# A change to a kernel

A Trainium2 kernel in raw Bass. Each change is traced through the code before it is run; then its result is given, and at the end why.

## The inputs

From the reference program:

~~~python
D_MODEL = 1024
BATCH = 1
SEQ = 1024
DEPTH = 1
DEC_BATCH = 8
DEC_SEQ = 8
PAST_LEN = 2048
PAGE_SIZE = 128
HEAD_DIM = 64
MLA_HEADS = 8
MLA_Q_RANK = 256
MLA_KV_RANK = 128
MLA_NOPE = 64
MLA_ROPE = 32
MLA_V = 64
DIL_HEADS = 8
DIL_PAIRS = ((128, 1), (512, 4), (2048, 16))
MAX_WINDOW = 2048
D_MIX = MLA_HEADS * MLA_V + DIL_HEADS * HEAD_DIM
IN_COLS = MLA_Q_RANK + MLA_KV_RANK + MLA_ROPE + 3 * DIL_HEADS * HEAD_DIM
D_FF = 2816
CONV_W = 3
ROPE_THETA = 10000.0
EPS = 1e-6
Q_BLOCK = 128
NEG = -1e30
MLA_SCALE = (MLA_NOPE + MLA_ROPE) ** -0.5
DIL_SCALE = HEAD_DIM ** -0.5
kernel_name = "hymba_mla_dilated_swa_convffn_step"
_drawn_inputs = setup_inputs
def setup_inputs(seed: int = 0) -> dict:
    key = jax.random.key(seed)
    ks = jax.random.split(key, 32)
    f32 = jnp.float32
    def nrm(k, shape, scale):
        return jax.random.normal(k, shape, f32) * scale
    def gain(k, shape):
        return 1.0 + 0.05 * jax.random.normal(k, shape, f32)
    n_pages = PAST_LEN // PAGE_SIZE
    n_pool = (DEC_BATCH * n_pages * 5) // 4
    w_buf = min(MAX_WINDOW, PAST_LEN)
    page_table = jax.random.permutation(ks[0], n_pool)[:DEC_BATCH * n_pages].reshape(DEC_BATCH, n_pages).astype(jnp.int32)
    return {
        "x_prompt": nrm(ks[1], (BATCH, SEQ, D_MODEL), 1.0),
        "x_sample": nrm(ks[2], (DEC_BATCH, DEC_SEQ, D_MODEL), 1.0),
        "cache_kv_latent": nrm(ks[3], (DEPTH, n_pool, PAGE_SIZE, MLA_KV_RANK), 1.0),
        "cache_k_rope": nrm(ks[4], (DEPTH, n_pool, PAGE_SIZE, MLA_ROPE), 1.0),
        "state_win_k": nrm(ks[5], (DEPTH, DEC_BATCH, w_buf, DIL_HEADS, HEAD_DIM), 1.0),
        "state_win_v": nrm(ks[6], (DEPTH, DEC_BATCH, w_buf, DIL_HEADS, HEAD_DIM), 1.0),
        "state_ffn_conv": nrm(ks[7], (DEPTH, DEC_BATCH, CONV_W - 1, D_FF), 1.0),
        "page_table": page_table,
        "g_attn": gain(ks[8], (DEPTH, D_MODEL)),
        "w_in": nrm(ks[9], (DEPTH, D_MODEL, IN_COLS), D_MODEL ** -0.5),
        "g_q_a": gain(ks[10], (DEPTH, MLA_Q_RANK)),
        "w_q_b": nrm(ks[11], (DEPTH, MLA_Q_RANK, MLA_HEADS * (MLA_NOPE + MLA_ROPE)), MLA_Q_RANK ** -0.5),
        "g_kv_a": gain(ks[12], (DEPTH, MLA_KV_RANK)),
        "w_uk": nrm(ks[13], (DEPTH, MLA_KV_RANK, MLA_HEADS * MLA_NOPE), MLA_KV_RANK ** -0.5),
        "w_uv": nrm(ks[14], (DEPTH, MLA_KV_RANK, MLA_HEADS * MLA_V), MLA_KV_RANK ** -0.5),
        "w_out": nrm(ks[15], (DEPTH, D_MIX, D_MODEL), D_MIX ** -0.5),
        "g_ffn": gain(ks[16], (DEPTH, D_MODEL)),
        "w_gate": nrm(ks[17], (DEPTH, D_MODEL, D_FF), D_MODEL ** -0.5),
        "w_up": nrm(ks[18], (DEPTH, D_MODEL, D_FF), D_MODEL ** -0.5),
        "conv_w": nrm(ks[19], (DEPTH, CONV_W, D_FF), CONV_W ** -0.5),
        "conv_b": nrm(ks[20], (DEPTH, D_FF), 0.01),
        "w_down": nrm(ks[21], (DEPTH, D_FF, D_MODEL), D_FF ** -0.5),
        "g_final": gain(ks[22], (D_MODEL,)),
    }
def setup_inputs(seed=0):
    import zlib
    import numpy as np
    out = dict(_drawn_inputs(seed))
    spreads = {}
    factors = {'cache_k_rope': 3.695, 'g_q_a': 8.0, 'conv_b': 8.0}
    for name, (base, spread) in spreads.items():
        noise = np.random.default_rng([zlib.crc32(name.encode()), seed]).standard_normal(out[name].shape)
        drawn = base * np.exp(spread * noise) if base else spread * noise
        out[name] = __import__('jax').numpy.asarray(drawn.astype(out[name].dtype))
    for name, factor in factors.items():
        out[name] = (out[name] * factor).astype(out[name].dtype)
    return out
~~~

## The kernel

This version passes the check below. Parts that the changes do not touch are left out, as marked.

~~~python
import concourse.bass as bass
from concourse import mybir
from contextlib import ExitStack
import numpy as np
F32 = mybir.dt.float32
F32R = mybir.dt.float32r
I32 = mybir.dt.int32
ALU = mybir.AluOpType
ACT = mybir.ActivationFunctionType
AX = mybir.AxisListType
P = 128
D_MODEL = 1024
SEQ = 1024
DEC_B = 8
DEC_T = 8
PAST = 2048
# ... lines 17 to 26 left out
EPS = 1e-6
NEG = -1e30
HUGE = 3e38
# ... lines 30 to 33 left out
PT = SEQ // P
NT = PT + 1
NS = DEC_B * DEC_T
TOK = SEQ + NS
KC = D_MODEL // P
HW = HEADS * HD
PAGES = PAST // PAGE
PAIRS = HEADS // 2
# ... lines 42 to 44 left out
GROUPS = ((0, G0), (G0, HW), (G0 + HW, HW), (G0 + 2 * HW, HW))
# ... lines 46 to 94 left out
    last = False
    def __init__(self, n, half, odd):
        self.n, self.half, self.odd = n, half, odd
        self.first = isinstance(n, int) and n == 0
        self.second = isinstance(n, int) and n == 1
# ... lines 100 to 102 left out
    def of(n):
        step = Step(n, n // 2, n % 2)
        if n:
            step.back = Step.of(n - 1)
        return step
def staged(eng, prep, main, count=NT, lead=None):
    turns = (count - 2) // 2
    if lead is None:
        prep(Step.of(0))
        prep(Step.of(1))
    else:
        lead()
    main(Step.of(0))
    with eng.Fori(0, turns) as it:
        for u in range(2):
            here = Step(it * 2 + (1 + u), it + u, (1 + u) % 2)
            ahead = Step(it * 2 + (2 + u), it + 1, u)
            ahead.back = here
            prep(ahead)
            main(here)
    for n in range(2 * turns + 1, count):
        here, ahead = Step.of(n), Step.of(n + 1)
        here.last = n == count - 1
        if not here.last:
            ahead.last = n + 1 == count - 1
            prep(ahead)
        main(here)
def project(nc, sem, io):
    ctx = ExitStack()
    with ctx:
        sb = lambda n, s, d=F32: ctx.enter_context(nc.sbuf_tensor(n, s, d))
        ps = lambda n, s: ctx.enter_context(nc.psum_tensor(n, s, F32))
# ... lines 135 to 162 left out
        xms, xrs, cms, crs, half, eps = (st[:, a:b] for a, b in ((0, 1), (1, 2), (2, 4), (4, 6), (6, 8), (8, 10)))
        zp = [ps(f"zp{g}", [P, 512]) for g in range(4)]
        xp = [ps(f"xp{i}", [P, 4, P]) for i in range(2)]
        cp = ps("cp", [P, 1024])
        S = {n: sem(n) for n in (
            "p_const wload0 wload1 wload2 wload3 xload0 xload1 rload0 rload1 w_hi w_lo p_half x_ms x_eps x_rs xn_ok xT_ps xT_hi xT_lo "
            "z0_ps z1_ps z2_ps z3_ps c_ms c_eps c_rs cn_ok cT_ps cT_hi cT_lo kr_a kr_ok d_a dq_ok dk_ok dv_ok "
            "q_ps q_nope q_a q_ok kv_ps k_nope k_rope v_ok "
            "o_c o_kr o_dq o_dk o_dv o_q o_k o_v sink").split()}
        wi = io["w_in"].rearrange("(k p) n -> p k n", p=P)
        loads = []
        for g, (c0, n) in enumerate(GROUPS):
# ... lines 175 to 193 left out
        block = ctx.enter_context(nc.Block())
# ... lines 195 to 263 left out
        def _(pool):
            nc.gpsimd.memset(half, -0.5).then_inc(S["p_half"], 1)
            nc.gpsimd.memset(eps, EPS).then_inc(S["p_half"], 1)
            pool.wait_ge(S["p_half"], 2)
            def rows_root(t):
                pool.wait_ge(S["x_ms"], t.n + 1)
                nc.gpsimd.tensor_tensor(xms, xms, eps[:, 0:1], ALU.add).then_inc(S["x_eps"], 1)
                pool.wait_ge(S["x_eps"], t.n + 1)
                nc.gpsimd.tensor_tensor(xrs, xms, half[:, 0:1], ALU.pow).then_inc(S["x_rs"], 1)
            def main(t):
                pool.wait_ge(S["c_ms"], t.n + 1)
                nc.gpsimd.tensor_tensor(cms, cms, eps, ALU.add).then_inc(S["c_eps"], 1)
                pool.wait_ge(S["c_eps"], t.n + 1)
                nc.gpsimd.tensor_tensor(crs, cms, half, ALU.pow).then_inc(S["c_rs"], 1)
                if not ends(t):
                    rows_root(t.after_next())
            def lead():
                rows_root(Step.of(0))
                rows_root(Step.of(1))
            staged(pool, lambda t: None, main, lead=lead)
# ... lines 284 to 340 left out
            def lead():
                square(Step.of(0))
                weights(0, 4)
                prep(Step.of(0))
                weights(4, 8)
                square(Step.of(1))
                prep(Step.of(1))
                weights(8, len(loads))
# ... lines 349 to 413 left out
            def lead():
                normalize(Step.of(0))
                weights(0, 4)
                prep(Step.of(0))
                weights(4, 8)
                normalize(Step.of(1))
                prep(Step.of(1))
                weights(8, len(loads))
# ... lines 422 to 434 left out
            def product(out, terms, done):
                n = len(terms) * 3
                i = 0
                for lh, ll, rh, rl in terms:
                    for a, b in ((lh, rh), (lh, rl), (ll, rh)):
                        last = nc.tensor.matmul(out, a, b, start=(i == 0), stop=(i == n - 1))
                        i += 1
                if done:
                    last.then_inc(S[done], 1)
# ... lines 444 to 479 left out
        self.banks = [ps(f"{tag}_bank{i}", [P, 512]) for i in range(count)]
        self.S = {n: sem(f"{tag}_{n}") for n in ("bank_ps", "bank_hi", "bank_d", "bank_a")}
        self.use, self.by, self.free, self.high = {}, [], {}, {}
# ... lines 483 to 485 left out
        self.by = [e for e, _ in used["tensor"]]
        self.use = {e: u for u, e in enumerate(self.by)}
        self.high = {e: n + 1 for n, e in enumerate(e for e, kind in used["scalar"] if kind == "hd")}
# ... lines 489 to 508 left out
        self.nc, self.io, self.kind, self.ring = nc, io, kind, ring
# ... lines 510 to 530 left out
        self.S = {n: sem(t(n)) for n in (
            "table q_in0 q_in1 k_in0 k_in1 v_in k_lo k_ok v_hi v_lo neg_go exp recip norm o_ps o_a o_d o_out0 o_out1 sink").split()}
# ... lines 533 to 598 left out
        for e, _ in E:
# ... lines 600 to 606 left out
        S, io, nc = self.S, self.io, self.nc
# ... lines 608 to 637 left out
    def gpsimd(self, pool, e):
        S, nc = self.S, self.nc
        if e[0] == "over":
            k = e[1]
            s = k % PT
            w = (s + 1) * P
            pool.wait_ge(S["recip"], k + 1)
            for h in range(2):
                p = self.pr[:, k % 2, h, 0:w]
                nc.gpsimd.tensor_scalar(p, p, self.rden[:, k % 2, h:h + 1], 1.0, ALU.mult, ALU.mult)\
                    .then_inc(S["norm"], 1)
        elif e[0] == "split_v":
            n = e[1]
            pool.wait_ge(S["v_in"], 16 * n + 16)
            if n >= 2:
                pool.wait_ge(S["o_ps"], (n - 1) * PT)
            vh, vl = self.vh[n % 2], self.vl[n % 2]
            nc.gpsimd.tensor_scalar(vh[:], self.vn[:], 1.0, 1.0, ALU.mult, ALU.mult).then_inc(S["v_hi"], 1)
            pool.wait_ge(S["v_hi"], n + 1)
            nc.gpsimd.tensor_tensor(vl[:], self.vn[:], vh[:].bitcast(F32), ALU.subtract).then_inc(S["v_lo"], 1)
    def scalar(self, act, e):
        S, R, nc = self.S, self.ring.S, self.nc
# ... lines 660 to 703 left out
        S, R, nc = self.S, self.ring.S, self.nc
# ... lines 705 to 756 left out
        S, R, nc = self.S, self.ring.S, self.nc
# ... lines 758 to 813 left out
class LatentSide:
    def __init__(self, nc, sem, sb, ps, io, prompt):
        self.nc, self.io = nc, io
# ... lines 817 to 847 left out
        self.S = {n: sem("m_" + n) for n in (
            "pages const q_in w_in new_in c_new0 c_new1 c_new2 qn_ok q3_h q3_l w_h w_l rw3_h rw3_l pre_h "
            "r3_h r3_l c_hi cs neg_go turn_go exp recip stored").split()}
# ... lines 851 to 899 left out
    def half(self, b):
        return slice(b % 2 * NS, b % 2 * NS + NS)
    def sync(self, sp, e):
        S, io = self.S, self.io
# ... lines 904 to 942 left out
        S, nc = self.S, self.nc
# ... lines 944 to 977 left out
        S, R, nc = self.S, self.ring.S, self.nc
# ... lines 979 to 1045 left out
    def vector(self, dve, e):
        S, R, nc = self.S, self.ring.S, self.nc
# ... lines 1048 to 1073 left out
        elif k in ("s", "s_new"):
# ... lines 1075 to 1077 left out
            if k == "s":
                src, tab, cols = bank[rows, :], self.zero[rows, 0:512], slice(512 * h, 512 * h + 512)
            else:
                src, tab, cols = bank[rows, 0:DEC_T], self.fresh[rows, :], slice(PAST, PAST + DEC_T)
# ... lines 1082 to 1087 left out
            low, at = HUGE, 0
            if k == "s":
                self.ring.done(dve, ("s", e[1] - 1) if h else ("s_new", b))
                low, at = self.st[rows, h:h + 1], h + 1
# ... lines 1092 to 1114 left out
    def tensor(self, pe, e):
        S, R, nc = self.S, self.ring.S, self.nc
        k = e[0]
        def product(out, terms):
            for i, (a, b) in enumerate(terms):
                last = nc.tensor.matmul(out, a, b, start=(i == 0), stop=(i == len(terms) - 1))
            return last
# ... lines 1122 to 1189 left out
        elif k in ("p", "p_new"):
# ... lines 1191 to 1195 left out
            if k == "p":
                for j in range(8):
                    at = (8 * e[2] + j) * P
# ... lines 1199 to 1217 left out
        elif k == "final":
            self.ring.done(pe, ("fold", DEC_B - 1))
            pe.wait_ge(S["w_l"], 1)
            for h in range(HEADS):
                cols = slice(h // 2 * P, h // 2 * P + P)
# ... lines 1223 to 1256 left out
def latent_attention(nc, sem, io):
    with ExitStack() as ctx:
        sb = lambda n, s, d=F32: ctx.enter_context(nc.sbuf_tensor(n, s, d))
        ps = lambda n, s: ctx.enter_context(nc.psum_tensor(n, s, F32))
# ... lines 1261 to 1266 left out
        block = ctx.enter_context(nc.Block())
        @block.sync
        def _(sp):
            for i, e in turns["sync"]:
                sides[i].sync(sp, e)
            for side in sides:
                side.sync_end(sp)
        @block.gpsimd
        def _(pool):
            for i, e in turns["gpsimd"]:
                sides[i].gpsimd(pool, e)
        @block.scalar
        def _(act):
            for i, e in turns["scalar"]:
                sides[i].scalar(act, e)
        @block.vector
        def _(dve):
            for i, e in turns["vector"]:
                sides[i].vector(dve, e)
        @block.tensor
        def _(pe):
            for i, e in turns["tensor"]:
                sides[i].tensor(pe, e)
class WindowSide:
    def __init__(self, nc, sem, sb, ps, io, prompt):
        self.nc, self.io = nc, io
# ... lines 1293 to 1310 left out
        self.SC, self.O = (ps(f"w_{n}_ps", [P, 512]) for n in "so")
        self.S = {n: sem("w_" + n) for n in (
            "const q_in k_in0 k_in1 k_in2 k_new0 k_new1 k_new2 v_in0 v_in1 v_new0 v_new1 pads neg_go turn_go "
            "qb s_ps s_free exp recip v_hi v_ok o_ps o_ok stored").split()}
        self.plan()
    KEYS = ((96, 96, 96, 96), (96 + DEC_T, 96, 96, 96), (P, P, P, P))
    AT = (0, 384, 776)
# ... lines 1318 to 1349 left out
    def half(self, b):
# ... lines 1351 to 1362 left out
        S, io = self.S, self.io
# ... lines 1364 to 1385 left out
    def gpsimd(self, pool, e):
        S, nc = self.S, self.nc
        if e[0] == "setup":
            for a in (*self.qb_h, *self.qb_l):
                nc.gpsimd.memset(a[:].bitcast(F32), 0.0).then_inc(S["pads"], 1)
        elif e[0] == "v_split":
            m = e[1]
            b, u = divmod(m, 3)
            pool.wait_ge(S[f"v_in{m % 2}"], 16 * (m // 2) + 16)
            if u == 1:
                pool.wait_ge(S[f"v_new{m % 2}"], 16 * len([x for x in range(m + 1) if x % 3 == 1 and x % 2 == m % 2]))
            if m >= 2:
                pool.wait_ge(S["o_ps"], m - 1)
            v, hi, lo = self.v[m % 2], self.v_h[m % 2], self.v_l[m % 2]
            parts = ([(FAR_ROWS, 0, 4)], [(FAR_ROWS + DEC_T, 0, 1), (FAR_ROWS, 1, 4)], [(P, 0, 4)])[u]
            for n, t0, t1 in parts:
                nc.gpsimd.tensor_scalar(hi[0:n, t0:t1], v[0:n, t0:t1], 1.0, 1.0, ALU.mult, ALU.mult).then_inc(S["v_hi"], 1)
            pool.wait_ge(S["v_hi"], m + 1 + (m + 2) // 3)
            for n, t0, t1 in parts:
                last = nc.gpsimd.tensor_tensor(lo[0:n, t0:t1], v[0:n, t0:t1], hi[0:n, t0:t1].bitcast(F32), ALU.subtract)
            last.then_inc(S["v_ok"], 1)
    def scalar(self, act, e):
        S, R, nc = self.S, self.ring.S, self.nc
# ... lines 1409 to 1411 left out
        elif e[0] == "q_block":
# ... lines 1413 to 1418 left out
            for qb, qT in ((self.qb_h[b % 2], self.qT_h), (self.qb_l[b % 2], self.qT_l)):
                block = qb[:, b % 2 * NS:].rearrange("p (i n) -> p i n", i=PAIRS)
# ... lines 1421 to 1447 left out
    def vector(self, dve, e):
        S, R, nc = self.S, self.ring.S, self.nc
# ... lines 1450 to 1459 left out
        elif e[0] == "score":
# ... lines 1461 to 1466 left out
            cols = slice(self.AT[u], self.AT[u] + w)
# ... lines 1468 to 1501 left out
    def tensor(self, pe, e):
        S, R, nc = self.S, self.ring.S, self.nc
# ... lines 1504 to 1510 left out
        elif e[0] == "k_turn":
# ... lines 1512 to 1518 left out
            at = 0
# ... lines 1520 to 1539 left out
        elif e[0] == "p_turn":
# ... lines 1541 to 1544 left out
            for t in range((8, 4)[i]):
                u = 2 if i else t // 4
                at = self.AT[u] + sum(self.KEYS[u][:t % 4])
# ... lines 1548 to 1570 left out
def dilated_attention(nc, sem, io):
    with ExitStack() as ctx:
        sb = lambda n, s, d=F32: ctx.enter_context(nc.sbuf_tensor(n, s, d))
        ps = lambda n, s: ctx.enter_context(nc.psum_tensor(n, s, F32))
        ring = Ring(nc, sem, ps, "l", 5)
        prompt = PromptSide(nc, sem, sb, ps, io, 1, ring)
        sample = WindowSide(nc, sem, sb, ps, io, prompt)
# ... lines 1578 to 1580 left out
        block = ctx.enter_context(nc.Block())
        @block.sync
        def _(sp):
            for i, e in turns["sync"]:
                sides[i].sync(sp, e)
            for side in sides:
                side.sync_end(sp)
        @block.gpsimd
        def _(pool):
            for i, e in turns["gpsimd"]:
                sides[i].gpsimd(pool, e)
        @block.scalar
        def _(act):
            for i, e in turns["scalar"]:
                sides[i].scalar(act, e)
        @block.vector
        def _(dve):
            for i, e in turns["vector"]:
                sides[i].vector(dve, e)
        @block.tensor
# ... lines 1601 to 1649 stand in the diff
            def main(t):
                pool.wait_ge(S["ms"], t.n + 1)
# ... lines 1652 to 1667 stand in the diff
                    act.wait_ge(S["x_ps"], t.n * 2)
# ... lines 1669 to 1674 stand in the diff
                    act.wait_ge(S["x_ps"], t.n * 2 + (i + 1))
                    n = P if not t.last else NS
# ... lines 1677 to 1693 stand in the diff
                    dve.wait_ge(S["x_in"], 32)
                    dve.wait_ge(S["const"], 16)
                    dve.wait_ge(S["pad"], 1)
                dve.wait_ge(S["m_ps"], t.n + 1)
                h = acc[:, bass.ds(t.n, 1), :].rearrange("p a d -> p (a d)")
                nc.vector.tensor_tensor(h, mp[t.odd][:], h, ALU.add).then_inc(S["h_ok"], 1)
                dve.wait_ge(S["rs"], t.n + 1)
                nc.vector.scalar_tensor_tensor(out=hn, in0=h, scalar=rs, in1=g[:], op0=ALU.mult,
                                               op1=ALU.mult).then_inc(S["hn_ok"], 1)
                if not ends(t):
                    split(t.after_next())
                for i in range(2):
                    dve.wait_ge(S["x_hi"], t.n * 2 + (i + 1))
                    n = P if not t.last else NS
                    cols = bass.ds(t.n * P, n)
                    nc.vector.tensor_tensor(hT_l[:, 4 * i:4 * i + 4, cols], xp[i][:, :, 0:n],
                                            hT_h[:, 4 * i:4 * i + 4, cols].bitcast(F32),
# ... lines 1711 to 1738 stand in the diff
                        pe.wait_ge(S["x_lo"], t.n * 2 - (1 - i))
# ... lines 1740 to 1747 stand in the diff
    LASTS = (DEC_B + 1) * (CONV_W - 1)
# ... lines 1749 to 1785 stand in the diff
            with eng.Fori(1, ITER - 1) as i:
# ... lines 1787 to 1794 stand in the diff
                    sp.wait_ge(S[n + "_lo"], f)
                sp.dma_start(w_raw[n][:], wsrc[n][:, :, bass.ds(f * P, P)]).then_inc(S[n + "_in"], 16)
            def load_d(i, start=False):
                if not start:
# ... lines 1799 to 1805 stand in the diff
            sp.dma_start(rows[taps:taps + CONV_W, :], io["conv_w"]).then_inc(S["rows"], 16)
            sp.dma_start(rows[taps + CONV_W:COEF, :], io["conv_b"]).then_inc(S["rows"], 16)
            def body(i, start=False):
                load("g", i * 2 + 1)
                load("u", i * 2 + 1)
                load_d(i, start)
                load("g", i * 2 + 2)
                load("u", i * 2 + 2)
# ... lines 1814 to 1817 left out
            def tail(i):
                for t in range(NT):
                    sp.wait_ge(S["y_ok"], t + 1)
                    dst, n = (io["y_prompt"][t * P:(t + 1) * P, :], P) if t < PT else (io["y_sample"], NS)
                    sp.dma_start(dst, (gc, sg)[t % 2][0:n, 0:D_MODEL]).then_inc(S[f"out{t % 2}"], 16)
                sp.wait_ge(S["last_ev"], (FC + 3) // 4)
                sp.dma_start(io["p_ffn_conv"], rows[0:CONV_W - 1, :]).then_inc(S["out"], 16)
                sp.dma_start(io["s_ffn_conv"], rows[CONV_W - 1:LASTS, :]).then_inc(S["out"], 16)
                for n, k in (("out", 2), ("out0", (NT + 1) // 2), ("out1", NT // 2)):
# ... lines 1827 to 1843 stand in the diff
            def move(i):
                n = (PAST - DEC_T) // MOVES
                for src, dst in (("state_win_k", "s_win_k"), ("state_win_v", "s_win_v")):
                    pool.dma_start(io[dst][:, bass.ds(i * n, n), :], io[src][:, bass.ds(i * n + DEC_T, n), :])\
                        .then_inc(io["moved"], 16)
            def body(i):
                split("g", i * 2 + 1)
                split("u", i * 2 + 1)
                split_d(i)
                move(i)
# ... lines 1854 to 1861 stand in the diff
                split("u", i * 2 + 1)
                split_d(i)
            def tail(i):
                for t in range(NT):
                    pool.wait_ge(S["ms"], t + 1)
                    nc.gpsimd.tensor_tensor(ms[t], ms[t], eps, ALU.add).then_inc(S["eps"], 1)
# ... lines 1868 to 1875 stand in the diff
            def chunk(i, c, more, down):
                f = i * 2 + c
# ... lines 1878 to 1880 left out
                act.wait_ge(S["g_ps"], f + 1)
# ... lines 1882 to 1884 left out
                nc.scalar.activation(gc[:, 0:MAIN], gp[:, 0:MAIN], ACT.Identity, scale=w2, bias=b).then_inc(S["sink"], 1)
# ... lines 1886 to 1891 left out
                nc.scalar.copy(l[:, 0:CONV_W - 1], gsp[:, SAMPLE - CONV_W + 1:SAMPLE]).then_inc(S["sink"], 1)
# ... lines 1893 to 1898 left out
                if not start:
                    act.wait_ge(S["a_lo"], f)
                nc.scalar.activation(sg[:], gc[:], ACT.Silu).then_inc(S["silu"], 1)
                if more:
                    act.wait_ge(S["u_ps"], f + 1)
                    high("u", f + 1)
# ... lines 1905 to 1907 left out
                nc.scalar.copy(a_hi[:, c, 0:TOK], sg[:]).then_inc(S["a_hi"], 1)
                if c == 0:
# ... lines 1910 to 1917 stand in the diff
                chunk(0, 0, True, False)
# ... lines 1919 to 1925 left out
            def tail(i):
                for t in range(NT):
# ... lines 1928 to 1930 left out
                    nc.scalar.activation((gc, sg)[t % 2][:, 0:D_MODEL], acc[:, t, :], ACT.Square, scale=D_MODEL ** -0.5,
                                         accum_out=ms[t]).then_inc(S["ms"], 1)
                for q in range((FC + 3) // 4):
                    n = min(4, FC - 4 * q)
                    act.wait_ge(S["last_ps"], q + 1)
                    src = (gp, gp, up, up)[q % 4][:, (q % 2) * 512:(q % 2) * 512 + n * P]
# ... lines 1937 to 1944 stand in the diff
                        n = i * DT + (2 * t + h - DT + 1)
                        dve.wait_ge(S["d_ps"], n)
                        a = acc[:, t, h * 512:(h + 1) * 512]
                        nc.vector.tensor_tensor(a, dp[h][:], a, ALU.add).then_inc(S["d_add"], 1)
                    yield t
            def chunk(i, c, down):
# ... lines 1951 to 1975 left out
                nc.vector.tensor_tensor(sg[:, 0:MAIN], up[:, 0:MAIN], sg[:, 0:MAIN], ALU.mult).then_inc(S["mul"], 1)
                dve.wait_ge(S["a_hi"], f + 1)
                nc.vector.tensor_tensor(a_lo[:, c, 0:TOK], sg[:], a_hi[:, c, 0:TOK].bitcast(F32), ALU.subtract)\
                    .then_inc(S["a_lo"], 1)
# ... lines 1980 to 1984 left out
            def tail(i):
                def last(t):
                    dve.wait_ge(S["rs"], t + 1)
                    nc.vector.scalar_tensor_tensor(out=(gc, sg)[t % 2][:, 0:D_MODEL], in0=acc[:, t, :], scalar=rs[t],
# ... lines 1989 to 1991 left out
                        last(t - 1)
# ... lines 1993 to 2000 stand in the diff
                if not (isinstance(f, int) and f == 0):
                    pe.wait_ge(S[free], f)
                    if n == "g":
                        pe.wait_ge(S["copied"], f)
                for k in range(KC):
                    for i, (w, x) in enumerate(((w_hi, hT_h), (w_hi, hT_l), (w_lo, hT_h))):
                        s, e = k == 0 and i == 0, k == KC - 1 and i == 2
                        for c0, c1 in ((0, 512), (512, MAIN)):
# ... lines 2009 to 2014 stand in the diff
                for t in range(NT):
                    for h in range(2):
# ... lines 2017 to 2019 left out
                        for c in range(2):
                            for j, (a, w) in enumerate(((a_hi, d_hi), (a_hi, d_lo), (a_lo, d_hi))):
                                last = nc.tensor.matmul(dp[h][:], a[:, c, t * P:(t + 1) * P],
                                                        w[:, c, h * 512:(h + 1) * 512], start=(c == 0 and j == 0),
# ... lines 2024 to 2038 stand in the diff
            def body(i):
                product("g", i * 2)
                product("u", i * 2)
                down(i)
                product("g", i * 2 + 1)
                product("u", i * 2 + 1)
            def tail(i):
                down(i)
                for q in range((FC + 3) // 4):
# ... lines 2048 to 2050 left out
                    for j in range(n):
                        dst = (gp, gp, up, up)[q % 4][0:LASTS, (q % 2) * 512 + j * P:(q % 2) * 512 + (j + 1) * P]
                        last = nc.tensor.transpose(dst, lasts[:, 4 * q + j, :], ident[:])
                    last.then_inc(S["last_ps"], 1)
            first(0)
            body(1)
# ... lines 2057 to 2072 stand in the diff
                    used.append(own.enter_context(nc.semaphore(name)))
                    return used[-1]
                phase(nc, sem, io)
# ... lines 2076 to 2114 left out
    arrays, io = {}, {}
# ... lines 2116 to 2119 left out
        io[name] = ap.rearrange(_VIEWS[name]) if name in _VIEWS else ap
    for name, shape in _OUTS:
        ap = nc.dram_tensor(f"out_{name}", shape, F32, kind="ExternalOutput").ap()
        io[name] = ap.rearrange(_VIEWS[name])
    for name, shape in _SCRATCH.items():
        io[name] = nc.dram_tensor(f"scratch_{name}", shape, F32, kind="Internal").ap()
# ... lines 2126 to 2128 left out
~~~

## The check

Each version is built for the chip and then run in the instruction-level simulator with its race detector on. The run must end, and the outputs must be finite and agree with the reference within bounds. A version can fail by a data race, a semaphore race, a deadlock, NaN or inf, wrong values, a read of memory that it has not written, or a refusal by the build. The simulator fills memory that was never written with NaN and refuses most reads of bytes that still belong to an earlier tile.

## Change 1, to the kernel above

~~~diff
--- before.py
+++ after.py
@@ -1601,49 +1601,47 @@
         def _(pe):
             for i, e in turns["tensor"]:
                 sides[i].tensor(pe, e)
-def output_projection(nc, sem, io):
-    acc, hT_h, hT_l = io["acc"], io["hT_h"], io["hT_l"]
-    ctx = ExitStack()
-    with ctx:
+def output_projection(nc, sem, io, banks, ahead):
+    acc, hT_h, hT_l, wide, turn = io["acc"], io["hT_h"], io["hT_l"], banks["wide"], banks["turn"]
+    with ExitStack() as ctx:
         sb = lambda n, s, d=F32: ctx.enter_context(nc.sbuf_tensor(n, s, d))
-        ps = lambda n, s: ctx.enter_context(nc.psum_tensor(n, s, F32))
         wh = sb("o_wh", [P, KC, D_MODEL], F32R)
         wl = sb("o_wl", [P, KC, D_MODEL], F32R)
         work = sb("o_work", [P, 2, D_MODEL])
         stage = work[:, 0, :].rearrange("p (k t) -> p k t", k=KC)
         hn = work[:, 1, :]
+        second = hn.rearrange("p (k t) -> p k t", k=KC)
         oT_h = [sb(f"o_th{i}", [P, KC, P], F32R) for i in range(2)]
         oT_l = [sb(f"o_tl{i}", [P, KC, P], F32R) for i in range(2)]
         g = sb("o_g", [P, D_MODEL])
         ident = io["ident_sb"]
         st = sb("o_st", [P, 4])
         ms, rs, half, eps = (st[:, i:i + 1] for i in range(4))
-        mp = [ps(f"o_m{i}", [P, D_MODEL]) for i in range(2)]
-        xp = [ps(f"o_x{i}", [P, 4, P]) for i in range(2)]
+        mp = wide
+        xp = [t[:].rearrange("p (k n) -> p k n", k=4) for t in turn]
         S = {n: sem("o_" + n) for n in (
-            "const x_in w_in0 w_in1 w_in2 w_in3 w_in4 w_in5 w_in6 w_in7 t_in w_hi w_lo t_hi t_lo m_ps h_ok ms eps rs hn_ok x_ps x_hi x_lo c_half pad").split()}
+            "const x_in w_in0 w_in1 w_in2 w_in3 w_in4 w_in5 w_in6 w_in7 t_in t_in1 w_hi w_lo t_hi t_lo m_ps h_ok ms eps rs hn_ok x_ps x_hi x_lo c_half pad").split()}
         ends = lambda t: isinstance(t.n, int) and t.n > NT - 3
-        block = ctx.enter_context(nc.Block())
-        @block.sync
-        def _(sp):
+        def sync(sp):
             w = io["w_out"].rearrange("(k p) n -> p k n", p=P)
             def load(t, cols, n):
-                if not t.first:
+                if not t.first and not t.second:
                     sp.wait_ge(S["t_lo"], t.n)
-                sp.dma_start(stage[:, :, 0:n], io["s_o"].rearrange("k p t -> p k t")[:, :, cols]).then_inc(S["t_in"], 16)
+                sp.dma_start((second if t.second else stage)[:, :, 0:n], io["s_o"].rearrange("k p t -> p k t")[:, :, cols])\
+                    .then_inc(S["t_in1" if t.second else "t_in"], 16)
             load(Step.of(0), slice(0, P), P)
+            load(Step.of(1), slice(P, 2 * P), P)
             for k in range(KC):
                 sp.dma_start(acc[:, k, :], w[:, k, :]).then_inc(S[f"w_in{k}"], 16)
             sp.dma_start(g[:], io["g_ffn"].partition_broadcast(P)).then_inc(S["const"], 16)
+            ahead["sync"](sp)
             sp.dma_start(acc[0:NS, PT, :], io["x_sample"]).then_inc(S["x_in"], 16)
-            load(Step.of(1), slice(P, 2 * P), P)
             sp.wait_ge(S["w_lo"], KC)
             sp.dma_start(acc[:, 0:PT, :], io["x_prompt"].rearrange("(t p) d -> p t d", p=P)).then_inc(S["x_in"], 16)
             with sp.Fori(2, PT) as n:
                 load(Step(n, None, None), bass.ds(n * P, P), P)
             load(Step.of(PT), slice(SEQ, TOK), NS)
-        @block.gpsimd
-        def _(pool):
+        def gpsimd(pool):
             nc.gpsimd.memset(half, -0.5).then_inc(S["c_half"], 1)
             nc.gpsimd.memset(eps, EPS).then_inc(S["c_half"], 1)
             pool.wait_ge(S["c_half"], 2)
@@ -1652,16 +1650,19 @@
                 nc.gpsimd.tensor_tensor(ms, ms, eps, ALU.add).then_inc(S["eps"], 1)
                 pool.wait_ge(S["eps"], t.n + 1)
                 nc.gpsimd.tensor_tensor(rs, ms, half, ALU.pow).then_inc(S["rs"], 1)
+            ahead["gpsimd"](pool)
             main(Step.of(0))
             with pool.Fori(1, NT) as n:
                 main(Step(n, None, None))
-        @block.scalar
-        def _(act):
+        def scalar(act):
             def split(t):
-                act.wait_ge(S["t_in"], t.n * 16 + 16)
+                if t.second:
+                    act.wait_ge(S["t_in1"], 16)
+                else:
+                    act.wait_ge(S["t_in"], 16 if t.first else t.n * 16)
                 if not t.first and not t.second:
                     act.wait_ge(S["m_ps"], t.n - 1)
-                nc.scalar.copy(oT_h[t.odd][:], stage).then_inc(S["t_hi"], 1)
+                nc.scalar.copy(oT_h[t.odd][:], second if t.second else stage).then_inc(S["t_hi"], 1)
             def main(t):
                 act.wait_ge(S["h_ok"], t.n + 1)
                 if not t.first:
@@ -1669,6 +1670,8 @@
                     act.wait_ge(S["rs"], t.n)
                 nc.scalar.activation(hn, acc[:, bass.ds(t.n, 1), :].rearrange("p a d -> p (a d)"), ACT.Square,
                                      scale=D_MODEL ** -0.5, accum_out=ms).then_inc(S["ms"], 1)
+                if t.last:
+                    ahead["scalar_last"](act)
                 if not ends(t):
                     split(t.after_next())
                 for i in range(2):
@@ -1677,17 +1680,16 @@
                     nc.scalar.copy(hT_h[:, 4 * i:4 * i + 4, bass.ds(t.n * P, n)], xp[i][:, :, 0:n]).then_inc(S["x_hi"], 1)
             def lead():
                 split(Step.of(0))
+                split(Step.of(1))
                 for k in range(KC):
                     act.wait_ge(S[f"w_in{k}"], 16)
                     nc.scalar.copy(wh[:, k, :], acc[:, k, :]).then_inc(S["w_hi"], 1)
-                split(Step.of(1))
+                ahead["scalar"](act)
             staged(act, lambda t: None, main, lead=lead)
-        @block.vector
-        def _(dve):
-            nc.vector.memset(acc[NS:P, PT, :], 0.0).then_inc(S["pad"], 1)
+        def vector(dve):
             def split(t):
                 dve.wait_ge(S["t_hi"], t.n + 1)
-                nc.vector.tensor_tensor(oT_l[t.odd][:], stage, oT_h[t.odd][:].bitcast(F32),
+                nc.vector.tensor_tensor(oT_l[t.odd][:], second if t.second else stage, oT_h[t.odd][:].bitcast(F32),
                                         ALU.subtract).then_inc(S["t_lo"], 1)
             def main(t):
                 if t.first:
@@ -1711,28 +1713,45 @@
                                             ALU.subtract).then_inc(S["x_lo"], 1)
             def lead():
                 split(Step.of(0))
+                split(Step.of(1))
                 for k in range(KC):
                     dve.wait_ge(S["w_hi"], k + 1)
                     nc.vector.tensor_tensor(wl[:, k, :], acc[:, k, :], wh[:, k, :].bitcast(F32),
                                             ALU.subtract).then_inc(S["w_lo"], 1)
-                split(Step.of(1))
+                ahead["vector"](dve)
+                nc.vector.memset(acc[NS:P, PT, :], 0.0).then_inc(S["pad"], 1)
             staged(dve, lambda t: None, main, lead=lead)
-        @block.tensor
-        def _(pe):
+        def tensor(pe):
+            def part(t, k, c):
+                cols = slice(c * 512, c * 512 + 512)
+                for i, (a, b) in enumerate(((oT_h, wh), (oT_h, wl), (oT_l, wh))):
+                    last = nc.tensor.matmul(mp[t.odd][:, cols], a[t.odd][:, k, :], b[:, k, cols],
+                                            start=(k == 0 and i == 0), stop=(k == KC - 1 and i == 2))
+                return last
             def prep(t):
                 pe.wait_ge(S["t_lo"], t.n + 1)
-                if not t.first and not t.second:
-                    pe.wait_ge(S["h_ok"], t.n - 1)
+                pe.wait_ge(S["h_ok"], t.n - 1)
                 for c in range(2):
-                    cols = slice(c * 512, c * 512 + 512)
                     for k in range(KC):
-                        if t.first and c == 0:
+                        last = part(t, k, c)
+                last.then_inc(S["m_ps"], 1)
+            LAG = 3
+            def lead():
+                for k in range(KC + LAG):
+                    for t, at in ((Step.of(0), k), (Step.of(1), k - LAG)):
+                        if not 0 <= at < KC:
+                            continue
+                        if at == 0:
+                            pe.wait_ge(S["t_lo"], t.n + 1)
+                        if t.first:
                             pe.wait_ge(S["w_lo"], k + 1)
-                        for i, (a, b) in enumerate(((oT_h, wh), (oT_h, wl), (oT_l, wh))):
-                            last = nc.tensor.matmul(mp[t.odd][:, cols], a[t.odd][:, k, :], b[:, k, cols],
-                                                    start=(k == 0 and i == 0), stop=(k == KC - 1 and i == 2))
-                last.then_inc(S["m_ps"], 1)
+                        for c in range(2):
+                            last = part(t, at, c)
+                        if at == KC - 1:
+                            last.then_inc(S["m_ps"], 1)
             def main(t):
+                if t.last:
+                    ahead["tensor"](pe)
                 pe.wait_ge(S["hn_ok"], t.n + 1)
                 for i in range(2):
                     if not t.first:
@@ -1740,8 +1759,9 @@
                     for k in range(4):
                         last = nc.tensor.transpose(xp[i][:, k, :], hn[:, (4 * i + k) * P:(4 * i + k + 1) * P], ident[:])
                     last.then_inc(S["x_ps"], 1)
-            staged(pe, prep, main)
-def gated_mlp(nc, sem, io):
+            staged(pe, prep, main, lead=lead)
+        return S, sync, gpsimd, scalar, vector, tensor
+def gated_mlp(nc, sem, io, ctx, gate, banks, ahead, O):
     acc, hT_h, hT_l = io["acc"], io["hT_h"], io["hT_l"]
     PAD = NT * P
     COEF = DEC_B * (CONV_W - 1) + CONV_W + 1
@@ -1749,37 +1769,35 @@
     ITER = FC // 2
     MAIN = 832
     REST, SAMPLE = TOK - MAIN, SEQ - MAIN
-    ctx = ExitStack()
-    with ctx:
+    if True:
         sb = lambda n, s, d=F32: ctx.enter_context(nc.sbuf_tensor(n, s, d))
-        ps = lambda n, s: ctx.enter_context(nc.psum_tensor(n, s, F32))
         w_raw = {n: sb(f"f_{n}raw", [P, KC, P]) for n in "gu"}
-        w_hi = {n: sb(f"f_{n}h", [P, KC, P], F32R) for n in "gu"}
-        w_lo = {n: sb(f"f_{n}l", [P, KC, P], F32R) for n in "gu"}
+        w_hi = {"g": gate[0], "u": sb("f_uh", [P, KC, P], F32R)}
+        w_lo = {"g": gate[1], "u": sb("f_ul", [P, KC, P], F32R)}
+        first_raw = acc[:, PT, :].rearrange("p (k n) -> p k n", k=KC)
         d_raw = sb("f_draw", [P, 2, D_MODEL])
         d_hi = sb("f_dh", [P, 2, D_MODEL], F32R)
         d_lo = sb("f_dl", [P, 2, D_MODEL], F32R)
-        a_hi = sb("f_ah", [P, 2, PAD], F32R)
-        a_lo = sb("f_al", [P, 2, PAD], F32R)
-        gc = sb("f_gc", [P, TOK])
-        sg = sb("f_sg", [P, TOK])
         gx = sb("f_gx", [P, DEC_B, DEC_T + CONV_W - 1])
         rows = sb("f_rows", [COEF, D_FF])
         coef = sb("f_coef", [P, FC, COEF])
         lasts = sb("f_lasts", [P, FC, LASTS])
         g = sb("f_g", [P, D_MODEL])
+        gc = sb("f_gc", [P, TOK])
+        sg = sb("f_sg", [P, TOK])
+        a_hi = sb("f_ah", [P, 2, PAD], F32R)
+        a_lo = sb("f_al", [P, 2, PAD], F32R)
         ident = io["ident_sb"]
         st = sb("f_st", [P, 2 * NT + 2])
         ms, rs = ([st[:, a * NT + t:a * NT + t + 1] for t in range(NT)] for a in range(2))
         half, eps = st[:, 2 * NT:2 * NT + 1], st[:, 2 * NT + 1:2 * NT + 2]
-        gp, up = ps("f_gp", [P, SEQ]), ps("f_up", [P, SEQ])
-        gsp, usp = ps("f_gsp", [P, 512]), ps("f_usp", [P, 512])
-        dp = [ps(f"f_dp{i}", [P, 512]) for i in range(2)]
+        up, gp = banks["wide"]
+        gsp, usp = banks["rest"]
+        dp = banks["turn"]
         S = {n: sem("f_" + n) for n in (
             "const rows g_in u_in d_in g_hi u_hi d_hi g_lo u_lo d_lo g_ps u_ps d_ps coef_ps coef copied gx_ok tap1 conv "
             "conv_s1 conv_s silu mul_s mul a_hi a_lo d_add pad c_half ms eps rs y_ok out out0 out1 last_ps last_ev sink").split()}
         DT = NT * 2
-        block = ctx.enter_context(nc.Block())
         taps = DEC_B * (CONV_W - 1)
         def sweep(eng, first, body, end, tail):
             first(0)
@@ -1787,8 +1805,7 @@
                 body(i)
             end(ITER - 1)
             tail(ITER)
-        @block.sync
-        def _(sp):
+        def sync(sp):
             wsrc = {"g": io["w_gate"].rearrange("(k p) n -> p k n", p=P), "u": io["w_up"].rearrange("(k p) n -> p k n", p=P)}
             def load(n, f, start=False):
                 if not start:
@@ -1799,7 +1816,7 @@
                     sp.wait_ge(S["d_lo"], i)
                 sp.dma_start(d_raw[:], io["w_down"].rearrange("(f p) n -> p f n", p=P)[:, bass.ds(i * 2, 2), :])\
                     .then_inc(S["d_in"], 16)
-            load("g", 0, True)
+            sp.wait_ge(O["m_ps"], NT)
             load("u", 0, True)
             sp.dma_start(g[:], io["g_final"].partition_broadcast(P)).then_inc(S["const"], 16)
             sp.dma_start(rows[0:taps, :], io["state_ffn_conv"]).then_inc(S["rows"], 16)
@@ -1827,17 +1844,19 @@
                     sp.wait_ge(S[n], 16 * k)
                 sp.wait_ge(io["moved"], io["moves"])
             sweep(sp, lambda i: body(i, True), body, end, tail)
-        @block.gpsimd
-        def _(pool):
-            nc.gpsimd.memset(half, -0.5).then_inc(S["c_half"], 1)
-            nc.gpsimd.memset(eps, EPS).then_inc(S["c_half"], 1)
-            for c in range(2):
-                for a in (a_hi, a_lo):
-                    nc.gpsimd.memset(a[:, c, TOK:PAD].bitcast(F32), 0.0).then_inc(S["pad"], 1)
+        def gpsimd(pool):
             def split(n, f):
                 pool.wait_ge(S[n + "_hi"], f + 1)
                 nc.gpsimd.tensor_tensor(w_lo[n][:], w_raw[n][:], w_hi[n][:].bitcast(F32), ALU.subtract)\
                     .then_inc(S[n + "_lo"], 1)
+            split("u", 0)
+            nc.gpsimd.memset(half, -0.5).then_inc(S["c_half"], 1)
+            nc.gpsimd.memset(eps, EPS).then_inc(S["c_half"], 1)
+            pool.wait_ge(O["m_ps"], NT)
+            pool.wait_ge(O["x_ps"], 2 * NT)
+            for c in range(2):
+                for a in (a_hi, a_lo):
+                    nc.gpsimd.memset(a[:, c, TOK:PAD].bitcast(F32), 0.0).then_inc(S["pad"], 1)
             def split_d(i):
                 pool.wait_ge(S["d_hi"], i + 1)
                 nc.gpsimd.tensor_tensor(d_lo[:], d_raw[:], d_hi[:].bitcast(F32), ALU.subtract).then_inc(S["d_lo"], 1)
@@ -1854,8 +1873,6 @@
                 split("g", i * 2 + 2)
                 split("u", i * 2 + 2)
             def first(i):
-                split("g", 0)
-                split("u", 0)
                 body(0)
             def end(i):
                 split("g", i * 2 + 1)
@@ -1868,8 +1885,7 @@
                     pool.wait_ge(S["eps"], t + 1)
                     nc.gpsimd.tensor_tensor(rs[t], ms[t], half, ALU.pow).then_inc(S["rs"], 1)
             sweep(pool, first, body, end, tail)
-        @block.scalar
-        def _(act):
+        def scalar(act):
             def high(n, f):
                 act.wait_ge(S[n + "_in"], f * 16 + 16)
                 nc.scalar.copy(w_hi[n][:], w_raw[n][:]).then_inc(S[n + "_hi"], 1)
@@ -1910,8 +1926,6 @@
                     act.wait_ge(S["d_in"], i * 16 + 16)
                     nc.scalar.copy(d_hi[:], d_raw[:]).then_inc(S["d_hi"], 1)
             def first(i):
-                high("g", 0)
-                high("u", 0)
                 act.wait_ge(S["coef_ps"], 1)
                 nc.scalar.copy(coef[:].rearrange("p f n -> p (f n)"), usp[:, 0:FC * COEF]).then_inc(S["coef"], 1)
                 act.wait_ge(S["coef"], 1)
@@ -1937,8 +1951,7 @@
                     last = nc.scalar.copy(rows[0:LASTS, q * 512:q * 512 + n * P], src[0:LASTS])
                     last.then_inc(S["last_ev"], 1)
             sweep(act, first, body, end, tail)
-        @block.vector
-        def _(dve):
+        def vector(dve):
             def adds(i):
                 for t in range(NT):
                     for h in range(2):
@@ -1993,8 +2006,7 @@
                 last(NT - 1)
             dve.wait_ge(S["const"], 16)
             sweep(dve, pair(False), pair(True), pair(True), tail)
-        @block.tensor
-        def _(pe):
+        def tensor(pe):
             def product(n, f):
                 out, outs, free, done = {"g": (gp, gsp, "conv", "g_ps"), "u": (up, usp, "mul", "u_ps")}[n]
                 pe.wait_ge(S[n + "_lo"], f + 1)
@@ -2009,6 +2021,12 @@
                             nc.tensor.matmul(out[:, c0:c1], w[n][:, k, :], x[:, k, c0:c1], start=s, stop=e)
                         last = nc.tensor.matmul(outs[:, 0:REST], w[n][:, k, :], x[:, k, MAIN:TOK], start=s, stop=e)
                 last.then_inc(S[done], 1)
+            def first_gate(out, c0, c1):
+                for k in range(KC):
+                    for i, (w, x) in enumerate(((w_hi, hT_h), (w_hi, hT_l), (w_lo, hT_h))):
+                        last = nc.tensor.matmul(out, w["g"][:, k, :], x[:, k, c0:c1], start=(k == 0 and i == 0),
+                                                stop=(k == KC - 1 and i == 2))
+                return last
             def down(i):
                 pe.wait_ge(S["a_lo"], i * 2)
                 pe.wait_ge(S["d_lo"], i)
@@ -2024,15 +2042,17 @@
                                                         stop=(c == 1 and j == 2))
                         last.then_inc(S["d_ps"], 1)
             def first(i):
-                pe.wait_ge(S["const"], 16)
                 pe.wait_ge(S["rows"], 48)
-                pe.wait_ge(S["pad"], 4)
                 for f in range(FC):
                     last = nc.tensor.transpose(usp[:, f * COEF:(f + 1) * COEF], rows[:, f * P:(f + 1) * P],
                                                ident[0:COEF, 0:COEF])
                 last.then_inc(S["coef_ps"], 1)
-                product("g", 0)
+                pe.wait_ge(O["x_lo"], 2 * NT)
+                first_gate(gsp[:, 0:REST], MAIN, TOK).then_inc(S["g_ps"], 1)
+                pe.wait_ge(S["const"], 16)
+                pe.wait_ge(S["pad"], 4)
                 pe.wait_ge(S["coef"], 1)
+                pe.wait_ge(O["h_ok"], NT)
                 product("u", 0)
                 product("g", 1)
                 product("u", 1)
@@ -2057,16 +2077,70 @@
             with pe.Fori(2, ITER) as i:
                 body(i)
             tail(ITER)
-PHASES = (project, latent_attention, dilated_attention,
-          output_projection, gated_mlp)
+        def sync_ahead(sp):
+            sp.dma_start(first_raw, io["w_gate"].rearrange("(k p) n -> p k n", p=P)[:, :, 0:P]).then_inc(S["g_in"], 16)
+            sp.wait_ge(S["g_lo"], 1)
+        def gpsimd_ahead(pool):
+            pool.wait_ge(S["g_hi"], 1)
+            nc.gpsimd.tensor_tensor(w_lo["g"][:], first_raw, w_hi["g"][:].bitcast(F32), ALU.subtract).then_inc(S["g_lo"], 1)
+        def scalar_ahead(act):
+            act.wait_ge(S["g_in"], 16)
+            nc.scalar.copy(w_hi["g"][:], first_raw).then_inc(S["g_hi"], 1)
+        def scalar_last(act):
+            act.wait_ge(S["u_in"], 16)
+            nc.scalar.copy(w_hi["u"][:], w_raw["u"][:]).then_inc(S["u_hi"], 1)
+        def vector_ahead(dve):
+            dve.wait_ge(S["g_lo"], 1)
+        def tensor_ahead(pe):
+            pe.wait_ge(S["g_lo"], 1)
+            pe.wait_ge(O["h_ok"], PT)
+            pe.wait_ge(O["x_lo"], 2 * PT - 2)
+            for k in range(KC):
+                for i, (w, x) in enumerate(((w_hi, hT_h), (w_hi, hT_l), (w_lo, hT_h))):
+                    for c0, c1 in ((0, 512), (512, MAIN)):
+                        nc.tensor.matmul(gp[:, c0:c1], w["g"][:, k, :], x[:, k, c0:c1], start=(k == 0 and i == 0),
+                                         stop=(k == KC - 1 and i == 2))
+        ahead.update({"sync": sync_ahead, "gpsimd": gpsimd_ahead, "scalar": scalar_ahead, "scalar_last": scalar_last,
+                      "vector": vector_ahead, "tensor": tensor_ahead})
+        return sync, gpsimd, scalar, vector, tensor
+def output_and_mlp(nc, sem, io):
+    with ExitStack() as ctx:
+        sb = lambda n, s, d=F32: ctx.enter_context(nc.sbuf_tensor(n, s, d))
+        ps = lambda n, s: ctx.enter_context(nc.psum_tensor(n, s, F32))
+        io = {**io, "acc": sb("acc", [P, NT, D_MODEL]), "hT_h": sb("hT_h", [P, KC, TOK], F32R),
+              "hT_l": sb("hT_l", [P, KC, TOK], F32R)}
+        gate = sb("f_gh", [P, KC, P], F32R), sb("f_gl", [P, KC, P], F32R)
+        banks = {"wide": [ps(f"wide{i}", [P, SEQ]) for i in range(2)], "turn": [ps(f"turn{i}", [P, 512]) for i in range(2)],
+                 "rest": [ps(f"rest{i}", [P, 512]) for i in range(2)]}
+        ahead = {}
+        O, *out = output_projection(nc, sem, io, banks, ahead)
+        mlp = gated_mlp(nc, sem, io, ctx, gate, banks, ahead, O)
+        block = ctx.enter_context(nc.Block())
+        @block.sync
+        def _(sp):
+            out[0](sp)
+            mlp[0](sp)
+        @block.gpsimd
+        def _(pool):
+            out[1](pool)
+            mlp[1](pool)
+        @block.scalar
+        def _(act):
+            out[2](act)
+            mlp[2](act)
+        @block.vector
+        def _(dve):
+            out[3](dve)
+            mlp[3](dve)
+        @block.tensor
+        def _(pe):
+            out[4](pe)
+            mlp[4](pe)
+PHASES = (project, latent_attention, dilated_attention, output_and_mlp)
 def hybrid_decoder_step(nc, io):
     with ExitStack() as ctx:
         io = {**io, "ident_sb": ctx.enter_context(nc.sbuf_tensor("ident_sb", [P, P], F32)), "moved": ctx.enter_context(nc.semaphore("moved")), "moves": 16 * 2 * MOVES}
         for phase in PHASES:
-            if phase is output_projection:
-                io["acc"] = ctx.enter_context(nc.sbuf_tensor("acc", [P, NT, D_MODEL], F32))
-                for n in ("hT_h", "hT_l"):
-                    io[n] = ctx.enter_context(nc.sbuf_tensor(n, [P, KC, TOK], F32R))
             with ExitStack() as own:
                 used = []
                 def sem(name):
~~~

### Trace

1. The diff, in order.
   - `output_projection` takes `banks`/`ahead`. `mp` becomes `wide`, `xp` becomes views of `turn`. `second` is a view of `hn`, and `t_in1` is new.
   - sync: tile 1 loads early into `second`, and `ahead["sync"]` comes before `x_sample`.
   - gpsimd, scalar and vector get ahead hooks. Scalar also gets `scalar_last`, and `split(1)` moves before the weights. The `pad` memset moves after the vector hook.
   - tensor: `lead` interleaves tiles 0 and 1 with `LAG = 3`.
   - `gated_mlp`: `w_hi/w_lo["g"]` come from `gate`, `first_raw` is `acc[:, PT, :]`, SBUF is reordered, banks are shared, and a wait on `O["m_ps"]` is added. Product g,0 is split into `tensor_ahead` (columns 0:832) and `first_gate` (832:1088).
   - `output_and_mlp` puts both bodies in one Block.

2. Tile loads. `load` for n=2 waits `t_lo` 2, so the splits of tiles 0 and 1 are done and `stage` is free. Load n waits `t_lo` n. `t_in` receives 16 from tile 0, 32 at n=2, 128 at n=8. `split` waits 16 for the first and `t.n * 16` otherwise: 32 at n=2, 128 at n=8. The counts match. No two DMAs on `t_in` are in flight together, because `t_lo` 2 follows ACT's wait for 16.

3. Is `second` overwritten too early? `hn` is first written by ACT's square in main(0), after `h_ok` 1. That needs `m_ps` 1, incremented by PE at k=7. At k=3 PE has waited `t_lo` 2 for tile 1, so DVE's read of `second` is complete. ACT's own copy produced `t_hi` 2 before that. The chain is made of semaphores only.

4. PE lead, by hand. k=0: waits `t_lo` 1 and `w_lo` 1, tile 0 slice 0. k=3: tile 0 slice 3, then `t_lo` 2 and tile 1 slice 0. k=7: tile 0 slice 7 increments `m_ps` to 1. k=8..10: tile 1 slices 5 to 7, `m_ps` to 2. Weights of slices up to 7 were awaited. Four groups are open at once, in four different banks (two halves of `wide0`, two of `wide1`), so no start flag clears another group's bits, which the Trainium skill's PSUM page ties to the bank. prep(2) then waits `h_ok` 1, prep(8) `h_ok` 7.

5. The loan of `acc[:, PT, :]`. SP loads gate weights (`g_in` 16), ACT copies (`g_hi` 1), Pool subtracts (`g_lo` 1). SP waits `g_lo` 1 before `x_sample`, and DVE waits `g_lo` 1 before the pad memset of partitions 64 to 127. Could this circle? ACT reaches its hook after `w_in0..7`, all issued by SP earlier; Pool only needs `g_hi`; none needs PE or `x_in`. It does not circle. `x_prompt` touches only tiles 0 to 7 and keeps its `w_lo` wait.

6. SBUF overlap after the inner `ExitStack` closes. Offsets from the end of `gate`, assuming stack placement:
   - output side: `o_wh` 0, `o_wl` 32768, `o_work` 65536 (`hn` 69632..73728), `oT_h` 73728, `oT_l` 81920, `o_g` 90112, `o_st` 94208..94224.
   - mlp side: graw 0, uraw 4096, `f_uh` 8192, `f_ul` 12288, draw 16384, dh 24576, dl 32768, gx 40960, rows 41280, coef 52544, lasts 54304, g 55888, gc 59984, sg 64336..68688, `f_ah` ..77904, `f_al` ..87120, `f_st` ..87200.

   `o_g` and `o_st` are beyond the mlp's end. Everything else but `hn` has its last reader before `m_ps` 9, since that needs `t_lo` 9 and all matmuls.

7. Is each mlp write past `m_ps` 9? SP waits `O["m_ps"], NT` before loading u. ACT's `scalar_last` waits `u_in` 16, hence past it. Pool's `split("u", 0)` waits `u_hi` 1, hence past it; the `half`/`eps` memsets of `f_st`, which lie over `oT_l[1]`, come after that. DVE enters by `const` 16, a DMA issued past it. ACT's coefficient copy follows `coef_ps`, which follows `rows` 48. None slips in earlier.

8. `hn` against `a_hi`. `a_hi` c=0 spans 68688..73296, covering `hn`; the pad piece 73040..73296 is inside it. Pool waits `O["x_ps"], 2 * NT` = 18, after the final transposes. ACT's `a_hi` write is past `g_ps` 1, which PE gives after those transposes. `sg` ends at 68688, 944 bytes below `hn`, so small padding does not matter. Suspicion answered by these two waits.

9. Space at the peak: `acc` 36864 + hT 69632 + gate 8192 + output side 94224 + ident 512 = 209424 bytes, against about 212,800. It fits by about 3,400 bytes with these printed tensors; PSUM is 8192 + 4096 + 4096 = 16384, exactly eight banks.

10. `tensor_ahead`, at PE main(8). It writes `gp` = `wide1`, last read by DVE for tile 7: `h_ok` PT = 8 covers it. Columns 0:832 need tiles 0 to 6, which end at 896; `x_lo` 14 = `2 * PT - 2` covers both halves of tile 6. DVE may then be reading `wide0` for tile 8, another bank. prep(8) has already issued, so `m_ps` 9 does not depend on these waits.

11. `scalar_last` blocks ACT before the `x_hi` copies of tile 8. Its `u_in` needs SP past `m_ps` 9 only, and PE gave that before its own main(8). Pool's `rs` 9 precedes its mlp part. No cycle appears.

12. Removed product("g", 0). Its `g_lo` wait is now in `tensor_ahead`. `first_gate` waits `x_lo` 18 and increments `g_ps` once, giving 1 as ACT expects. `usp` holds coefficients until `coef` 1, awaited before `product("u", 0)`. `up` = `wide0` is guarded by `O["h_ok"], NT`. `dp` = `turn` is free, since `x_lo` 18 follows the last reads of `xp`. Load g,1 waits `g_lo` 1 and `high("g", 1)` expects `g_in` 32; both fit.

13. Last tile: the load fills 64 columns of `stage`; the other 64 hold tile 7's data, written and finite. `hT` receives only `n = NS` columns, so nothing unwritten is read.

14. Operands: the new Pool instruction reads SBUF only, `first_raw` and `w_hi["g"]`. The Step fields used by the new branches are false for loop variables. Names unpack in order: `O, *out` yields five functions. Emission after the inner stack has closed rests on handles keeping their addresses; the printed code does not settle that.

15. Weighing: no fault found. The riskiest access is the mlp's `a_hi` pad and data over `hn`, closed by `pool.wait_ge(O["x_ps"], 2 * NT)` and by `g_ps`. Next is `gp` over `wide1`, closed by `pe.wait_ge(O["h_ok"], PT)`. What remains is the narrow space margin and the use of handles after release. The forecast is that the version passes.

Verdict before the run: it passes the check (chance of passing: 85 in 100).

### Result

The version passed the check. It also gave the right result on a Trainium2 chip.

## Why change 1 passed

A near version failed with a semaphore race:

~~~text
SemaphoreRace: Activation (I-15059) waits for semaphore $127 o_t_in >= 16, which can be met by SP (I-14817) (incremented it to 16) and also by SP (I-14818) (incremented it to 32): on hardware the wait may pass after either.
~~~

From that version to this one:

~~~diff
--- before.py
+++ after.py
@@ -1621,5 +1621,5 @@
         xp = [t[:].rearrange("p (k n) -> p k n", k=4) for t in turn]
         S = {n: sem("o_" + n) for n in (
-            "const x_in w_in0 w_in1 w_in2 w_in3 w_in4 w_in5 w_in6 w_in7 t_in w_hi w_lo t_hi t_lo m_ps h_ok ms eps rs hn_ok x_ps x_hi x_lo c_half pad").split()}
+            "const x_in w_in0 w_in1 w_in2 w_in3 w_in4 w_in5 w_in6 w_in7 t_in t_in1 w_hi w_lo t_hi t_lo m_ps h_ok ms eps rs hn_ok x_ps x_hi x_lo c_half pad").split()}
         ends = lambda t: isinstance(t.n, int) and t.n > NT - 3
         def sync(sp):
@@ -1628,5 +1628,6 @@
                 if not t.first and not t.second:
                     sp.wait_ge(S["t_lo"], t.n)
-                sp.dma_start((second if t.second else stage)[:, :, 0:n], io["s_o"].rearrange("k p t -> p k t")[:, :, cols]).then_inc(S["t_in"], 16)
+                sp.dma_start((second if t.second else stage)[:, :, 0:n], io["s_o"].rearrange("k p t -> p k t")[:, :, cols])\
+                    .then_inc(S["t_in1" if t.second else "t_in"], 16)
             load(Step.of(0), slice(0, P), P)
             load(Step.of(1), slice(P, 2 * P), P)
@@ -1656,5 +1657,8 @@
         def scalar(act):
             def split(t):
-                act.wait_ge(S["t_in"], t.n * 16 + 16)
+                if t.second:
+                    act.wait_ge(S["t_in1"], 16)
+                else:
+                    act.wait_ge(S["t_in"], 16 if t.first else t.n * 16)
                 if not t.first and not t.second:
                     act.wait_ge(S["m_ps"], t.n - 1)
~~~

The easiest break is the early load of tile 1. `load(Step.of(0), ...)` and `load(Step.of(1), ...)` are issued back to back, with no wait between them. In the near version both added 16 to `t_in`, so ACT's first wait for 16 could be met by either. That is the message: `o_t_in >= 16` met by SP (I-14817) and by SP (I-14818).

The message states that ambiguity. The Trainium skill's DMA page gives the mechanism: two DMAs in flight on one semaphore can fill the count together before the first has fully landed. The copy of `stage` could then read stale bytes on a chip (not run for the near version).

The passing version gives the second load its own count, `.then_inc(S["t_in1" if t.second else "t_in"], 16)`, and ACT waits `t_in1` 16 for it. `t_in` then runs 16 for tile 0, 32 for n=2 and 128 for n=8, matching `16 if t.first else t.n * 16`. Load n=2 waits `t_lo` 2, so tile 0's DMA has been awaited before `t_in` is used again.

The reused bytes of `hn` are kept by `pool.wait_ge(O["x_ps"], 2 * NT)` for the pads, and by `g_ps` for the `a_hi` data.

The trace in hindsight. The forecast was right. Step 2 decided it: it recounts `t_in` and shows that no two of its DMAs overlap.

Step 8 has one false span: "`a_hi` c=0 spans 68688..73296, covering `hn`". By its own layout `hn` runs to 73728, so its last 432 bytes lie under c=1. The closure stands, since both halves of `a_hi` are written by ACT only after `g_ps` 1 and c=1's pad starts at 77648.

Steps 6 and 14 rested on assumed stack placement and on handles staying valid after the inner `ExitStack` closes. The build and both passing runs show that those handles work; the exact offsets remain unprinted. The margin of about 3,400 bytes of step 9 recounts correctly, and the build fitted.

To carry over. When a DMA load is moved earlier so that it is issued beside another load with no wait between them, check whether both increment one semaphore and whether a wait asks for less than their sum; if so, the wait does not identify which data landed. After splitting the semaphore, recount every later threshold.
